# A change to a kernel

A Trainium2 kernel in raw Bass. Each change is traced through the code before it is run; then its result is given, and at the end why.

## The inputs

From the reference program:

~~~python
D_MODEL = 1024
BATCH = 1
SEQ = 128
DEPTH = 2
DEC_BATCH = 1
DEC_SEQ = 512
PAST_LEN = 128
GRID_W = 64
MIX_WIDTH = D_MODEL
CONV_CH = D_MODEL // 4
HYENA_CH = D_MODEL // 4
FOURIER_CH = D_MODEL // 4
HEAD_DIM = 64
N_Q_HEADS = (D_MODEL // 4) // HEAD_DIM
N_KV_HEADS = N_Q_HEADS // 2
Q_PER_KV = N_Q_HEADS // N_KV_HEADS
ATT_CH = N_Q_HEADS * HEAD_DIM
IN_COLS = 2 * CONV_CH + 3 * HYENA_CH + FOURIER_CH + (N_Q_HEADS + 2 * N_KV_HEADS) * HEAD_DIM
CONV_WIDTH = 31
SHORT_WIDTH = 3
HYENA_ORDER = 2
HYENA_EMB = 33
HYENA_FFN = 64
HYENA_DECAY_TARGET = 1e-2
HYENA_FAST_PCT = 0.3
HYENA_SLOW_PCT = 1.5
HYENA_SHIFT = 0.05
WINDOW = 128
ATT_BLOCK = 128
ROPE_BASE = 10000.0
N_GROUPS = 4
EXPERTS_PER_GROUP = 8
N_EXPERTS = N_GROUPS * EXPERTS_PER_GROUP
TOP_K = 2
D_EXPERT = 256
MOE_BLOCK = 256
N_MOD = 6
EPS = 1e-6
NEG_INF = -1e30
kernel_name = "hybrid_prefix_diffusion_trunk_step"
~~~

The reference program's inputs, by name, type and shape:

~~~text
x_prompt: float32 [1, 128, 1024]
x_sample: float32 [1, 512, 1024]
cache_k: float32 [1, 2, 128, 2, 64]
cache_v: float32 [1, 2, 128, 2, 64]
c: float32 [1, 1024]
c_ctx: float32 [1024]
ada_w: float32 [2, 1024, 6144]
ada_b: float32 [2, 6144]
norm1_g: float32 [2, 1024]
norm2_g: float32 [2, 1024]
w_in: float32 [2, 1024, 2048]
conv_dw_w: float32 [2, 31, 256]
conv_dw_b: float32 [2, 256]
conv_ln_g: float32 [2, 256]
conv_ln_b: float32 [2, 256]
hy_short_w: float32 [2, 3, 768]
hy_short_b: float32 [2, 768]
hy_fw1: float32 [2, 33, 64]
hy_fb1: float32 [2, 64]
hy_freq1: float32 [2, 64]
hy_fw2: float32 [2, 64, 64]
hy_fb2: float32 [2, 64]
hy_freq2: float32 [2, 64]
hy_fw3: float32 [2, 64, 1024]
hy_fb3: float32 [2, 1024]
hy_d: float32 [2, 2, 256]
attn_sink: float32 [2, 4]
w_out: float32 [2, 1024, 1024]
router_coarse_w: float32 [2, 1024, 4]
router_coarse_b: float32 [2, 4]
router_fine_w: float32 [2, 1024, 32]
router_fine_b: float32 [2, 32]
exp_gate: float32 [2, 32, 1024, 256]
exp_up: float32 [2, 32, 1024, 256]
exp_down: float32 [2, 32, 256, 1024]
norm_f_g: float32 [1024]
~~~

## The kernel

This version passes the check below. Parts that the changes do not touch are left out, as marked.

~~~python
import numpy as np
import concourse.bass as bass
from concourse import mybir
from contextlib import ExitStack
F32 = mybir.dt.float32
I32 = mybir.dt.int32
U32 = mybir.dt.uint32
ALU = mybir.AluOpType
ACT = mybir.ActivationFunctionType
AX = mybir.AxisListType
P = 128
D = 1024
KC = D // P
# ... lines 14 to 16 left out
DEPTH = 2
# ... lines 18 to 24 left out
NG, EPG, NE, FE = 4, 8, 32, 256
# ... lines 26 to 31 left out
HALF = D // 2
# ... lines 33 to 35 left out
NSTAT = NE - 2 * SLOTS
# ... lines 37 to 89 left out
def trunk(nc, io, out):
    ctx = ExitStack()
    with ctx:
# ... lines 93 to 119 left out
        ident, ones, mean_c, tri, mask_l, mask_r = [sq[:, i, :] for i in range(6)]
# ... lines 121 to 125 left out
        grow = sb("grow", [P, DEPTH, HALF])
# ... lines 127 to 192 left out
        fabs = [at(work, 3712, 2, 2, CH), at(work, 4096, 2, 2, CH)]
# ... lines 194 to 199 stand in the diff
        rtmp = at(work, 3072, 2, HALF)
# ... lines 201 to 212 left out
        gu_units = [[(0, 1), (3, 4), (6, 7)], [(0, 1), (3, 4), (6, 7), (9, 10)]]
# ... lines 214 to 239 left out
        before = kept(NT + 1, NE)
# ... lines 241 to 267 left out
        ps = ctx.enter_context(nc.psum_tensor("ps", [P, 8, 512], F32))
        G_dram = nc.dram_tensor("g_scratch", (DEPTH, 2, 2, 2, HALF), F32, kind="Internal").ap()
# ... lines 270 to 284 left out
        a_used = sem("a_used")
        row_ev = sem("row_ev")
        ada_t = sem("ada_t")
        mods_ok = sem("mods_ok")
# ... lines 289 to 356 left out
        hy_inv = sem("hy_inv")
        hy_zn = sem("hy_zn")
        gate_out = sem("gate_out")
# ... lines 360 to 413 left out
        per_layer = {s.num: n for s, n in (
            (a_used, 24), (row_ev, 3), (ada_t, 3), (mods_ok, 8), (par_ev, 3),
# ... lines 416 to 425 left out
            (hy_y, 6), (hy_inv, 4), (hy_zn, 4),
            (gate_out, 64), (gate_in, 32), (wo_mm, 10), (x_mid, 20), (hs_mm, 10), (hs_ev, 10),
            (hs_st[0], 48), (hs_st[1], 32), (ro_mm, 5), (ro_lg, 2), (ro_sub, 2), (ro_exp, 2), (ro_oh, 1), (ro_rank, 1), (ro_tab, 1),
            (ro_1h, 2), (ro_tm, 1), (ro_tok, 1), (ro_w, 1),
            (xg_in[0], 8 * NSTAT), (xg_in[1], 8 * NSTAT), (y_out[0], 8 * NSTAT - 16), (y_out[1], 8 * NSTAT - 16),
            (xt_mm, NSTAT), (xe_ok, NSTAT), (g_mm, NSTAT), (sg_ok, NSTAT), (hm_ok, NSTAT), (ht_mm, NSTAT),
            (he_ok, NSTAT), (y_mm, NSTAT), (ye_ok, NSTAT),
            *((s, 16) for s in yc_in), (yc_first, 5), (yc_sum, 10), (x_new, 5))}
        def nth(l, s, n):
            return per_layer[s.num] * l + n
        CONV_U, FOUR_U, ATT_U, HY_U, OUT_U = 0, 2, 3, 5, 8
# ... lines 437 to 443 stand in the diff
            return n % len(gu_units[l])
# ... lines 445 to 450 left out
        def gu_count(l, n):
            q = gu_slot(l, n)
            return w_count(l, OUT_U + q) + 32 * uses(l, gu_units, q, n + 1)
        def dn_count(l, n):
# ... lines 455 to 466 stand in the diff
            return before_[-1] + 1 if before_ else 0
# ... lines 468 to 489 left out
        def _(sp):
# ... lines 491 to 493 left out
            def ada_piece(p):
                l, b, k = p // 24, p % 24 // 8, p % 8
                if a_free(p):
                    sp.wait_ge(a_used, a_free(p))
                sp.dma_start(abuf(p, UNIT), io["ada_w"][l].rearrange("(p k) n -> p k n", k=KC)[:, k, UNIT * b:UNIT * (b + 1)]) \
                    .then_inc(a_sem(p), 16)
            def in_unit(l, j):
# ... lines 501 to 504 left out
                elif j == 6:
                    sp.wait_ge(fo_x, nth(l, fo_x, 5))
                elif j == 7:
# ... lines 508 to 513 stand in the diff
                if j == 0:
                    sp.wait_ge(at_mm, nth(l, at_mm, 5))
                else:
                    sp.wait_ge(hy_u, nth(l, hy_u, 2 * j + 1))
                if j == 3:
                    w = io["w_out"][l][3 * CH:4 * CH, :].rearrange("(g r d) n -> g d r n", g=2, r=2)
                    for g in range(2):
                        sp.dma_start(wbuf(OUT_U + j, 2, D)[g * HD:(g + 1) * HD], w[g]).then_inc(w_full[j % 4], 16)
                    return
                w = io["w_out"][l].rearrange("(i p) n -> p i n", p=P)
                sp.dma_start(wbuf(OUT_U + j, 2, D), w[:, 2 * j:2 * j + 2, :]).then_inc(w_full[j % 4], 16)
# ... lines 525 to 527 left out
            def half_turns(l):
                sp.wait_ge(at_ev, nth(l, at_ev, 6))
# ... lines 530 to 541 stand in the diff
            table(sq, "sq", const_in)
            sp.dma_start(X[:, 0:4, :], io["x_sample"][0].rearrange("(t p) d -> p t d", p=P)).then_inc(x_in, 16)
# ... lines 544 to 546 left out
            for p in range(8):
                ada_piece(p)
            for l in range(DEPTH):
# ... lines 550 to 552 left out
                    for dst, name in ((mix_p, "mix_p"), (mix_c, "mix_c"), (mix_s, "mix_s")):
                        table(dst, name, tab_in)
# ... lines 555 to 560 stand in the diff
                    for dst, name in ((rope, "rope"), (inv_p, "inv_p"), (iota, "iota")):
                        table(dst, name, tab_in)
                    for p in range(8, 18):
                        ada_piece(p)
# ... lines 565 to 568 left out
                if l == 0:
                    for p in range(18, 23):
                        ada_piece(p)
# ... lines 572 to 602 stand in the diff
                    sp.dma_start(units[u_], up[e]).then_inc(done, 16)
                def down_in(n, e, done):
                    sp.dma_start(units[dn_units[l][dn_slot(l, n)]], down[e]).then_inc(done, 16)
                def gate_up_next(n):
                    gate_up_in(n, l * NE + n, gu_sem(l, n) if n < NSTAT else d_wg[n % SLOTS])
                def down_next(n):
                    down_in(n, l * NE + n, dn_sem(l, n) if n < NSTAT else d_wd[n % SLOTS])
                gate = io["exp_gate"].rearrange("l e (p k) f -> (l e) p (k f)", k=KC)
                up = io["exp_up"].rearrange("l e (p k) f -> (l e) p (k f)", k=KC)
                down = io["exp_down"].rearrange("l e (p k) f -> (l e) p (k f)", k=2)
                ahead_g, ahead_d = len(gu_units[l]), len(dn_units[l])
                sp.wait_ge(hy_inv, nth(l, hy_inv, 4))
                gate_up_next(2)
                if l:
                    down_next(2)
# ... lines 618 to 624 stand in the diff
                if l:
                    sp.wait_ge(hs_mm, nth(l, hs_mm, 10))
                    gate_up_next(3)
                for n in range(NSTAT + SLOTS - ahead_d):
                    if n + ahead_d == NSTAT and l > 0:
                        sp.wait_ge(over_clear, l)
                    if n + ahead_g < NSTAT + SLOTS:
# ... lines 632 to 636 left out
                turns = sp.value_load(nturn[0:1, 0:1], min_val=SLOTS, max_val=(NBLK - NSTAT) // SLOTS)
                with sp.Fori(1, turns) as j:
                    for s in range(SLOTS):
                        e = sp.value_load(ebi[0:1, bass.ds(j * SLOTS + (s + NSTAT), 1)], min_val=0, max_val=NE - 1)
                        sp.wait_ge(d_g, j * SLOTS + (s - 1))
                        gate_up_in(NSTAT + s, l * NE + e, d_wg[s])
                        sp.wait_ge(d_y, j * SLOTS + (s - 1))
                        down_in(NSTAT + s, l * NE + e, d_wd[s])
# ... lines 645 to 650 left out
                    sp.wait_ge(d_yout[s], turns * 16 + 16)
# ... lines 652 to 660 stand in the diff
                    sp.sem_inc(over_clear)
# ... lines 662 to 668 left out
        def _(pool):
# ... lines 670 to 705 left out
            pool.memset(grow[:, :, :], 0.0).then_inc(set_up, 1)
            pool.memset(epsc[:, :], EPS).then_inc(set_up, 1)
            pool.wait_ge(set_up, 2)
            for l in range(DEPTH):
                for r0, name in ((0, "ada_b"), (6 * KC, "norm1_g"), (7 * KC, "norm2_g")):
                    src = io[name][l].rearrange("(r p) -> r p", p=P)
                    pool.dma_start(nbrow[l][r0:r0 + src.shape[0], :], src).then_inc(cond_in, 16)
# ... lines 713 to 721 left out
            pool.wait_ge(mods_ok, 3)
# ... lines 723 to 729 left out
            for l in range(DEPTH):
# ... lines 731 to 743 left out
                if l + 1 < DEPTH:
                    pool.wait_ge(kv_out, 32 * (l + 1))
                    pool.wait_ge(hy_zn, nth(l, hy_zn, 4))
# ... lines 747 to 762 left out
                for n in range(NSTAT):
# ... lines 764 to 766 left out
                    if n + SLOTS == NSTAT and l > 0:
                        pool.wait_ge(over_clear, l)
                    gather_rows(s, tabs[:, 0, n + SLOTS:n + SLOTS + 1], xg_in[s] if n + SLOTS < NSTAT else d_xg[s])
                    pool.wait_ge(ye_ok, nth(l, ye_ok, n + 1))
                    scatter_rows(s, tabs[:, 1, n:n + 1], y_out[s] if n + SLOTS < NSTAT else d_yout[s])
# ... lines 772 to 776 left out
                turns = pool.value_load(nturn[0:1, 0:1], min_val=SLOTS, max_val=(NBLK - NSTAT) // SLOTS)
                with pool.Fori(0, turns) as j:
                    for s in range(SLOTS):
# ... lines 780 to 783 left out
                        pool.tensor_copy(icol[:, s, 0:1], tabs[:, 0, bass.ds(j * SLOTS + (SLOTS + s + NSTAT), 1)])
                        pool.tensor_copy(icol[:, s, 1:2], tabs[:, 1, bass.ds(j * SLOTS + (s + NSTAT), 1)]).then_inc(d_ic, 1)
# ... lines 786 to 804 left out
        def _(pe):
            mm = nc.tensor.matmul
            tr = nc.tensor.transpose
            def ada(p):
                l, b, k = p // 24, p % 24 // 8, p % 8
                if k == 0 and p:
                    pe.wait_ge(row_ev, 3 * l + b)
                    pe.wait_ge(mods_ok, nth(l, mods_ok, (0, 3, 5)[b]))
                pe.wait_ge(a_sem(p), a_count(p))
                w = abuf(p, UNIT)
                for g in range(4):
                    last = mm(ps[32 * g:32 * g + 32, 5, :], c_act[:, k, :], w[:, 512 * g:512 * g + 512],
                              start=(k == 0), stop=(k == KC - 1))
                last.then_inc(a_used, 1)
            def ada_columns(l, b):
                pe.wait_ge(row_ev, 3 * l + b + 1)
                if b:
# ... lines 822 to 831 stand in the diff
                pe.wait_ge(fpar_in, 128 * (l + 1))
                tr(ps[0:FFN, b + 1, LP:LP + 4], frow[:, :], ident[0:4, 0:4])
# ... lines 834 to 875 left out
            def small_parameters(l):
# ... lines 877 to 879 left out
                for c in range(2):
                    tr(ps[:, b, c * ROWS:(c + 1) * ROWS], prm[:, c * P:(c + 1) * P], ident[0:ROWS, 0:ROWS])
                mm(ps[:, b, 104:144], ones[0:1, :], brow[:, :], start=True, stop=True)
                tr(ps[:, b, 144:272], ckv[:, 0, :], ident).then_inc(hy_lay, 1)
            def columns_of_x(l, n, t, banks):
                e = norm_event(l, n, t)
                pe.wait_ge(xn_ok, e + 1)
                rows = ycomb[t][:, 1, :] if l and n == 0 else xn[t % 2]
                for q in range(2):
                    for i in range(4):
                        k, dst = 4 * q + i, ps[:, banks[q], i * P:(i + 1) * P]
                        last = tr(dst, rows[:, k * P:(k + 1) * P], ident)
                    last.then_inc(n_mm, 1)
# ... lines 893 to 895 left out
            ada(0)
            filter_second(0)
            pe.wait_ge(cond_in, 224)
            for l in range(DEPTH):
                last = tr(ps[:, 4, 64 * l:64 * l + 64], nbrow[l], ident[0:64, 0:64])
            last.then_inc(ada_t, 1)
            for t in range(2):
                columns_of_x(0, 0, t, ((0, 1), (2, 3))[t % 2])
            ada(1)
# ... lines 905 to 907 left out
            for t in range(2, NT):
                pe.wait_ge(h_act, t - 1)
                pe.wait_ge(h_dve, t - 1)
                columns_of_x(0, 0, t, ((0, 1), (2, 3))[t % 2])
                filter_rows(0, 0, t)
                ada(t)
            filter_spectrum(0, 0, 0)
            ada(5)
            filter_spectrum(0, 0, 1)
            ada(6)
            filter_rest(0, 0)
            ada(7)
            ada_columns(0, 0)
            for l in range(DEPTH):
# ... lines 922 to 924 left out
                else:
                    pe.wait_ge(mods_ok, 3)
                pe.wait_ge(w_full[0], w_count(l, CONV_U))
                pe.wait_ge(w_full[1], w_count(l, CONV_U + 1))
                wc = [wbuf(CONV_U + h, 4, 512) for h in range(2)]
                for c in range(2):
                    for m in (2 + c, c):
                        for k in range(KC):
# ... lines 933 to 940 left out
                            place = 4 * (2 * c + (m < 2)) + k // 2
                            if l == 0 and k % 2 and 0 <= place - 1 < NT:
                                filter_rows(0, 1, place - 1)
                            elif l == 0 and k % 2 and place in (8, 10):
                                filter_spectrum(0, 1, place // 2 - 4)
                            elif l == 0 and k % 2 and place == 12:
# ... lines 947 to 952 stand in the diff
                w = wbuf(FOUR_U, KC, CH)
                pe.wait_ge(cv_glu, nth(l, cv_glu, 2))
                for t in range(NT):
# ... lines 956 to 966 stand in the diff
                for c in range(2):
                    for e in range(2):
# ... lines 969 to 972 left out
                        if l == 0:
                            ada(20 + 2 * c + e)
                for c in range(2):
                    mm(ps[:, 1 + c, 0:CH], fX[:, 4, c:CH:2], mix_p[:, 0, :], start=True, stop=True).then_inc(fo_a, 1)
                pe.wait_ge(w_full[3], w_count(l, ATT_U))
                pe.wait_ge(w_full[0], w_count(l, ATT_U + 1))
                wa = [wbuf(ATT_U + h, 4, 512) for h in range(2)]
                pe.wait_ge(fo_ae, nth(l, fo_ae, 6))
                for m, bank, col in ((0, 0, 0), (1, 1, 0), (2, 4, P)):
# ... lines 982 to 988 left out
                    if l == 0 and m == 0:
                        ada_columns(0, 2)
# ... lines 991 to 996 left out
                    last = mm(ps[:, 7, 0:256], hT[:, k, LS:T], wa[k // 4][:, k % 4, 256:512], start=(k == 0), stop=(k == KC - 1))
# ... lines 998 to 1004 stand in the diff
                        mm(ps[:, 3 + c, :], lhs, fA[:, c, q, 0:LS], start=(q == 0), stop=(q == 1))
# ... lines 1006 to 1013 left out
                for j in range(3):
                    pe.wait_ge(w_full[(HY_U + j) % 4], w_count(l, HY_U + j))
# ... lines 1016 to 1059 left out
                for i in range(NT):
                    lo, hi = max(i - 1, 0), min(i + 2, 4)
                    nk = 1 + hi - lo if i < 4 else 1
                    for h in range(4):
# ... lines 1064 to 1066 left out
                        for t in range(nk):
                            last = tr(ps[:, 4 + h % 2, t * P:(t + 1) * P], prob[:, h, t * P:(t + 1) * P], ident)
# ... lines 1069 to 1075 left out
                    for t in range(nk):
                        for kv in range(2):
                            if i == 4:
                                v = vtok[:, 4, kv * HD:(kv + 1) * HD]
                            elif t == 0:
# ... lines 1081 to 1089 left out
                for o in range(2):
                    for c in range(2):
                        if o:
                            pe.wait_ge(hy_zn, nth(l, hy_zn, c + 1))
                        for t in range(NT):
# ... lines 1095 to 1102 stand in the diff
                                  start=True, stop=True)
                    last.then_inc(hy_fz, 1)
                    for f in range(2):
                        for e in range(2):
                            for q in range(2):
                                for t in range(2):
                                    last = mm(ps[:, 2 * f + e, q * CH:(q + 1) * CH],
# ... lines 1110 to 1117 stand in the diff
                                if e == 0 and f == 0:
# ... lines 1119 to 1122 left out
                        for q in range(2):
# ... lines 1124 to 1131 stand in the diff
                    pe.wait_ge(w_full[j], w_count(l, OUT_U + j))
                wo = [wbuf(OUT_U + j, 2, D) for j in range(4)]
# ... lines 1134 to 1143 left out
                def rows_of_h(t):
                    for q in range(2):
                        for i in range(4):
                            last = tr(ps[:, 2 + q, i * P:(i + 1) * P], hT[:, 4 * q + i, t * P:(t + 1) * P], ident)
                        last.then_inc(hs_mm, 1)
                pe.wait_ge(par_in, 224 * (l + 1))
                if l == 0:
                    ada_columns(1, 0)
                for t in range(NT):
                    for h in range(2):
# ... lines 1154 to 1156 left out
                        for k in range(KC):
                            last = mm(ps[:, (4, 6, 7, 0)[n % 4], :], yT[:, k, t * P:(t + 1) * P],
# ... lines 1159 to 1174 stand in the diff
                            elif l == 0:
                                pe.wait_ge(mods_ok, nth(1, mods_ok, 3))
                            columns_of_x(l, 1, t - 1, (2, 3))
# ... lines 1178 to 1180 left out
                columns_of_x(l, 1, NT - 1, (7, 0))
# ... lines 1182 to 1196 left out
                def rows_in(s):
                    for k in range(4):
                        last = tr(ps[:, 0, k * P:(k + 1) * P], xg[:, s, k * P:(k + 1) * P], ident)
                    return last
                def gate_up(s, n):
                    w = [units[i].rearrange("p (k f) -> p k f", k=KC) for i in gu_units[l][gu_slot(l, n)]]
# ... lines 1203 to 1208 left out
                def hidden_in(s):
                    for k in range(2):
                        last = tr(ps[:, 2, k * BR:(k + 1) * BR], hid[BR:P, s, k:FE:2], ident[BR:P, BR:P])
# ... lines 1212 to 1221 left out
                for n in range(NSTAT):
# ... lines 1223 to 1226 left out
                    if l + 1 < DEPTH:
# ... lines 1228 to 1233 left out
                        elif n in (12, 13):
                            filter_spectrum(l + 1, 0, n - 12)
                        elif n == 14:
                            filter_rest(l + 1, 0)
                        elif 15 <= n < 15 + NT:
                            filter_rows(l + 1, 1, n - 15)
                        elif n in (20, 21):
                            filter_spectrum(l + 1, 1, n - 20)
                        elif n == 22:
                            filter_rest(l + 1, 1)
                        elif n == 24:
                            small_parameters(l + 1)
                    if n + 1 < NSTAT:
# ... lines 1247 to 1255 left out
                pe.wait_ge(ye_ok, nth(l, ye_ok, NSTAT))
                if l > 0:
                    pe.wait_ge(over_clear, l)
                turns = pe.value_load(nturn[0:1, 0:1], min_val=SLOTS, max_val=(NBLK - NSTAT) // SLOTS)
                pe.wait_ge(d_xg[0], 16)
                rows_in(0).then_inc(d_xt, 1)
                with pe.Fori(0, turns) as j:
                    for s in range(SLOTS):
# ... lines 1264 to 1266 left out
                        gate_up(s, NSTAT + s).then_inc(d_g, 1)
# ... lines 1268 to 1278 left out
                        down(s, NSTAT + s).then_inc(d_y, 1)
                pe.wait_ge(d_ye, turns * SLOTS + 1)
                if l + 1 < DEPTH:
# ... lines 1282 to 1284 left out
                    for t in range(NT):
                        e = norm_event(l + 1, 0, t)
# ... lines 1287 to 1293 stand in the diff
            def scaled_rows(l, n, t):
                act.wait_ge(st_dg, norm_event(l, n, t) + 1)
                rows = ycomb[t][:, 1, :] if l and n == 0 else xn[t % 2]
                A(rows, X[:, t, :], ACT.Copy, scale=stat[:, 2, n, t:t + 1]).then_inc(xn_ok, 1)
# ... lines 1298 to 1302 left out
            def modulate(l, n, t, bank):
                e = norm_event(l, n, t)
                g = 0 if t < 4 else 1
                act.wait_ge(n_mm, 2 * e + 1)
                for i in range(4):
                    last = A(hT[:, i, t * P:(t + 1) * P], ps[:, bank, i * P:(i + 1) * P], ACT.Identity,
                             scale=gain[:, l, n, i, g:g + 1], bias=mods[:, l, 2 * n, i, g:g + 1])
                last.then_inc(h_act, 1)
# ... lines 1311 to 1317 stand in the diff
            def filter_abs(l, o, t):
# ... lines 1319 to 1323 left out
            def filter_even(l, o, f):
# ... lines 1325 to 1328 left out
                A(ek[l][:, f, :, :], ps[:, FB, :].rearrange("p (q c) -> p q c", q=2), ACT.Copy).then_inc(hy_es, 1)
            def filter_store(l, o):
# ... lines 1331 to 1334 left out
                A(knew[:, :, 4, :], ps[:, FB, :].rearrange("p (q c) -> p q c", q=2), ACT.Copy).then_inc(hy_ke, 1)
# ... lines 1336 to 1346 left out
            def raw_rows(t):
                act.wait_ge(n_mm, 2 * t + 1)
                A(hT[:, 0:4, t * P:(t + 1) * P], ps[:, (0, 2)[t % 2], :].rearrange("p (k t) -> p k t", k=4), ACT.Copy).then_inc(h_act, 1)
# ... lines 1350 to 1371 left out
            ada_rows(0, 0)
            act.wait_ge(mods_ok, 3)
# ... lines 1374 to 1378 left out
            for l in range(DEPTH):
                for c in range(2):
# ... lines 1381 to 1383 left out
                    elif l == 0:
# ... lines 1385 to 1388 left out
                    act.wait_ge(cv_mm, nth(l, cv_mm, 2 * c + 1))
# ... lines 1390 to 1395 stand in the diff
                    ada_rows(0, 1)
                for t in range(NT):
                    act.wait_ge(fo_x, nth(l, fo_x, t + 1))
                    A(fX[:, t, :], ps[:, t, 0:CH], ACT.Copy).then_inc(fo_xe, 1)
                act.wait_ge(k_out, 32 * (l + 1))
                for c in range(2):
                    for e in range(2):
                        act.wait_ge(fo_a, nth(l, fo_a, 2 * c + e + 1))
                        A(feo[:, c, e, :, :], ps[:, (6, 7, 0, 3)[2 * c + e], :].rearrange("p (q t) -> p q t", q=2), ACT.Copy) \
                            .then_inc(fo_ae, 1)
                for c in range(2):
                    act.wait_ge(fo_a, nth(l, fo_a, 5 + c))
                    A(fA[:, c, :, LS:T], ps[:, 1 + c, 0:CH].rearrange("p (q t) -> p q t", q=2), ACT.Copy) \
                        .then_inc(fo_ae, 1)
                if l == 0:
                    ada_rows(0, 2)
                    act.wait_ge(ada_t, 3)
                for m in range(2):
                    act.wait_ge(at_mm, nth(l, at_mm, m + 1))
                    for (a, b), bank in ((GRP[0], m), (GRP[1], 2 + m)):
                        for h in range(2):
                            last = A(qraw[m * HD:(m + 1) * HD, h, a:b], ps[h * HD:(h + 1) * HD, bank, 0:b - a], ACT.Copy)
                        last.then_inc(at_ev, 1)
                act.wait_ge(at_mm, nth(l, at_mm, 3))
                A(kraw[:, 0:LS], ps[:, 4, :], ACT.Copy).then_inc(at_ev, 1)
                A(kraw[:, LS:T], ps[:, 2, P:2 * P], ACT.Copy).then_inc(at_ev, 1)
                act.wait_ge(at_mm, nth(l, at_mm, 4))
                A(vtok[:, 0:4, :], ps[:, 6, :].rearrange("p (t c) -> p t c", t=4), ACT.Copy).then_inc(at_ev, 1)
                act.wait_ge(at_mm, nth(l, at_mm, 5))
                A(vtok[:, 4, :], ps[:, 7, P:2 * P], ACT.Copy)
                A(kvo[:, :, :], ps[:, 7, 0:256].rearrange("p (q c) -> p q c", q=2), ACT.Copy).then_inc(at_ev, 1)
                for c in range(2):
                    act.wait_ge(fo_b, nth(l, fo_b, c + 1))
                    A(fm[:, c, 0:LS], ps[:, 3 + c, :], ACT.Copy)
                    A(fm[:, c, LS:T], ps[:, 5 + c, 0:LP], ACT.Copy).then_inc(fo_be, 1)
# ... lines 1431 to 1463 left out
                for i in range(NT):
                    nk = (3, 4, 4, 3, 1)[i]
                    for h in range(4):
# ... lines 1467 to 1469 left out
                        A(probT[:, h, 0:nk * P], ps[:, 4 + h % 2, 0:nk * P], ACT.Copy).then_inc(at_te, 1)
# ... lines 1471 to 1474 left out
                    A(yT[:, 6:8, i * P:(i + 1) * P], ps[:, 6, 0:2 * P].rearrange("p (q t) -> p q t", q=2), ACT.Copy) \
                        .then_inc(yd_ok, 1)
                for o in range(2):
                    for c in range(2):
                        act.wait_ge(hy_zt, nth(l, hy_zt, 2 * o + c + 1))
                        A(zs[:, 0:4, c * P:(c + 1) * P], ps[:, c, :].rearrange("p (t c) -> p t c", t=4), ACT.Copy)
                        A(zs[:, 4, c * P:(c + 1) * P], ps[:, 2 + c, 0:P], ACT.Copy).then_inc(hy_z, 1)
# ... lines 1482 to 1490 stand in the diff
                        if q == 0 and (l or t >= 2):
                            act.wait_ge(hs_st[t % 2], nth(l, hs_st[t % 2], 16 * (t // 2)))
                        A(htok[:, t % 2, :].rearrange("p (b k a) -> p k a b", b=KC, k=KC)[:, 4 * q:4 * q + 4, :, :],
                          ps[:, 2 + q, :].rearrange("p (k a b) -> p k a b", k=4, b=KC), ACT.Copy).then_inc(hs_ev, 1)
                    act.wait_ge(hs_ev, nth(l, hs_ev, 2 * t + 2))
                    act.dma_start(H_dram[t * P:(t + 1) * P, :], htok[:, t % 2, :]).then_inc(hs_st[t % 2], 16)
                for t in range(NT):
# ... lines 1498 to 1500 left out
                    statistics(l, 1, t, xn[t % 2])
# ... lines 1502 to 1512 stand in the diff
                act.wait_ge(ro_sub, nth(l, ro_sub, 2))
                A(emx[:, :], ediff[:, :], ACT.Exp).then_inc(ro_exp, 1)
                if l + 1 < DEPTH:
                    act.wait_ge(hy_zn, nth(l, hy_zn, 4))
# ... lines 1517 to 1520 left out
                def rows_out(s):
                    return A(xe[:, s, :, :], ps[:, 0, :].rearrange("p (k t) -> p k t", k=4), ACT.Copy)
                act.wait_ge(xt_mm, nth(l, xt_mm, 1))
                rows_out(0).then_inc(xe_ok, 1)
                for n in range(NSTAT):
# ... lines 1526 to 1528 left out
                    if n + 1 < NSTAT:
# ... lines 1530 to 1534 left out
                    A(ye[:, s, :], ps[:, 3, :], ACT.Copy).then_inc(ye_ok, 1)
                    if l + 1 < DEPTH:
                        if n == 3:
                            filter_sine(l + 1, 0)
                        elif n == 5:
                            filter_sine(l + 1, 1)
                        elif 6 <= n < 6 + NT:
                            filter_abs(l + 1, 0, n - 6)
                        elif n in (12, 13):
                            filter_even(l + 1, 0, n - 12)
                        elif n == 14:
                            filter_store(l + 1, 0)
                        elif 15 <= n < 15 + NT:
                            filter_abs(l + 1, 1, n - 15)
                        elif n in (20, 21):
                            filter_even(l + 1, 1, n - 20)
                        elif n == 22:
# ... lines 1552 to 1555 left out
                turns = act.value_load(nturn[0:1, 0:1], min_val=SLOTS, max_val=(NBLK - NSTAT) // SLOTS)
                act.wait_ge(d_xt, 1)
                rows_out(0).then_inc(d_xe, 1)
                with act.Fori(0, turns) as j:
                    for s in range(SLOTS):
# ... lines 1561 to 1566 left out
                        A(ye[:, s, :], ps[:, 3, :], ACT.Copy).then_inc(d_ye, 1)
# ... lines 1568 to 1571 left out
                def weigh(t):
                    act.wait_ge(yc_in[t], nth(l, yc_in[t], 16))
                    A(ycomb[t][:, 0, :], ycomb[t][:, 0, :], ACT.Copy, scale=wgt[0][:, t:t + 1]).then_inc(yc_first, 1)
                weigh(0)
                weigh(1)
                for t in range(NT + 2):
                    if t + 2 < NT:
                        weigh(t + 2)
# ... lines 1580 to 1586 stand in the diff
        @block.vector
        def _(dve):
# ... lines 1589 to 1602 left out
            def modulate(l, n, t, bank):
                e = norm_event(l, n, t)
                g = 0 if t < 4 else 1
                dve.wait_ge(n_mm, 2 * e + 2)
                for i in range(4):
                    last = V.tensor_scalar(hT[:, 4 + i, t * P:(t + 1) * P], ps[:, bank, i * P:(i + 1) * P],
                                           gain[:, l, n, 4 + i, g:g + 1], mods[:, l, 2 * n, 4 + i, g:g + 1], ALU.mult, ALU.add)
                last.then_inc(h_dve, 1)
            def add_bias(l, slot_, part, src):
                V.tensor_tensor(mods[:, l, slot_, :, :], src, bc(nb[:, l, part, :], 2), ALU.add).then_inc(mods_ok, 1)
            def norm_gain(l, n, ready):
# ... lines 1614 to 1625 stand in the diff
                    for part in range(2):
                        add_bias(l, part, part, src[:, 2 * part:2 * part + 2, :, 0:2])
                else:
                    src = ps[:, 5, 0:256].rearrange("p (q j r) -> p j q r", q=4, j=2)
                    add_bias(l, b + 1, b + 2, src[:, :, :, 0:2])
                if b != 1:
                    norm_gain(l, b // 2, 2 if b == 0 else 7)
# ... lines 1633 to 1707 left out
            conditioning(0, 0)
            for l in range(DEPTH):
# ... lines 1710 to 1729 left out
                    small_parameters(0)
# ... lines 1731 to 1738 stand in the diff
                                            prmT[:, c, R_DWB:R_DWB + 1], ALU.mult, ALU.add).then_inc(cv_tap, 1)
# ... lines 1740 to 1810 left out
                for o in range(2):
# ... lines 1812 to 1842 left out
                    for c in range(2):
                        dve.wait_ge(hy_inv, nth(l, hy_inv, 2 * o + c + 1))
# ... lines 1845 to 1850 left out
                        V.tensor_tensor(u[c], u[c], u[2 + 2 * o + c], ALU.mult).then_inc(hy_zn, 1)
# ... lines 1852 to 1859 left out
                def choose(a, b):
# ... lines 1861 to 1894 left out
                    if b == NT:
# ... lines 1896 to 1914 stand in the diff
                choose(EARLY, NT)
# ... lines 1916 to 1956 left out
                step(V.tensor_scalar(nturn[:, 1:2], cum[:, NE - 1:NE], float(NE - NSTAT + 1), None, ALU.add))
# ... lines 1958 to 1974 left out
                for n in range(NSTAT):
# ... lines 1976 to 1980 left out
                    if l + 1 < DEPTH:
                        if n == 2:
                            filter_sine(l + 1, 0)
                        elif n == 4:
                            filter_sine(l + 1, 1)
                        elif 6 <= n < 6 + NT:
# ... lines 1987 to 1989 left out
                        elif n in (12, 13):
                            filter_sums(l + 1, 0, n - 12)
                        elif n == 14:
                            filter_norm(l + 1, 0)
                        elif 15 <= n < 15 + NT:
                            filter_window(l + 1, 1, n - 15)
                        elif n in (20, 21):
                            filter_sums(l + 1, 1, n - 20)
                        elif n == 22:
                            filter_norm(l + 1, 1)
                        elif n == 24:
# ... lines 2001 to 2003 left out
                turns = dve.value_load(nturn[0:1, 0:1], min_val=SLOTS, max_val=(NBLK - NSTAT) // SLOTS)
# ... lines 2005 to 2014 left out
                for t in range(NT + 2):
# ... lines 2016 to 2024 left out
                    if t < NT:
                        dve.wait_ge(yc_sum, nth(l, yc_sum, 2 * t + 1))
# ... lines 2027 to 2033 stand in the diff
                            dve.wait_ge(tab_in, 160)
# ... lines 2035 to 2060 left out
~~~

## The check

Each version is built for the chip and then run in the instruction-level simulator with its race detector on. The run must end, and the outputs must be finite and agree with the reference within bounds. A version can fail by a data race, a semaphore race, a deadlock, NaN or inf, wrong values, a read of memory that it has not written, or a refusal by the build. The simulator fills memory that was never written with NaN and refuses most reads of bytes that still belong to an earlier tile.

## Change 1, to the kernel above

~~~diff
--- before.py
+++ after.py
@@ -194,6 +194,7 @@
         fsum = [at(work, 4736, 2, 2, CH), at(work, 5120, 2, 2, CH)]
         FB = 6
         adarow = at(work, 7168, HALF)
+        adarow_l = [adarow, grow[:, 0, :]]
         nbrow = [at(work, 5760 + l * P, P)[0:8 * KC, :] for l in range(DEPTH)]
         xn = [at(work, 2048, D), at(work, 6144, D)]
         g1b = at(work, 0, 2, D)
@@ -437,7 +438,8 @@
         def wbuf(j, *dims):
             return at(ring[:, j % 4, :], 0, *dims)
         def w_count(l, j):
-            return 16 * (2 + 3 * l + j // 4) + 16 * ((j % 4 == 3) * l + (j == OUT_U + 3)) + l * 32 * uses(0, gu_units, j % 4, NSTAT)
+            return 16 * (2 + 3 * l + j // 4) + 16 * ((j % 4 == 3) * l + (j == OUT_U + 3)) + l * 32 * uses(0, gu_units, j % 4, NSTAT) \
+                + 16 * l * apos[32:40].count(j % 4)
         def uses(l, slots, q, n):
             return len([i for i in range(n) if i % len(slots[l]) == q])
         def gu_slot(l, n):
@@ -455,12 +457,15 @@
             q = dn_slot(l, n)
             earlier = 16 * l * uses(0, dn_units, q, NSTAT) if q < SLOTS else 16 * apos.count(4)
             return earlier + 16 * uses(l, dn_units, q, n + 1)
-        apos = [(4, 5, 0, 1, 2, 3)[p] if p < 6 else 4 if 24 <= p < 32 else 4 + p % 2 for p in range(24 * DEPTH)]
+        apos = [(4, 5, 0, 1, 2, 3)[p] if p < 6 else 4 if 24 <= p < 32 or p >= 40 else 2 + p % 2 if p in (34, 35)
+                else 4 + p % 2 for p in range(24 * DEPTH)]
         def abuf(p, *dims):
             return at(ring[:, apos[p], :], 0, *dims)
         def a_sem(p):
             return w_full[apos[p]] if apos[p] < 4 else a_full[apos[p] - 4]
         def a_count(p):
+            if p >= 32 and apos[p] < 4:
+                return w_count(1, apos[p]) - 16 - 16 * apos[p:40].count(apos[p]) + 16
             return 16 * (apos[:p].count(apos[p]) + 1)
         def a_free(p):
             before_ = [n for n in range(p) if apos[n] == apos[p]]
@@ -508,6 +513,8 @@
                     sp.wait_ge(at_mm, nth(l, at_mm, 5))
                 elif l == 0:
                     sp.wait_ge(a_used, 3 + j)
+                elif j in (2, 3):
+                    sp.wait_ge(a_used, 33 + j)
                 w = io["w_in"][l].rearrange("(k p) n -> p k n", p=P)
                 sp.dma_start(wbuf(j, k1 - k0, n), w[:, k0:k1, lo:lo + n]).then_inc(w_full[j % 4], 16)
             def out_unit(l, j):
@@ -530,12 +537,12 @@
                 sp.wait_ge(cv_glu, nth(l, cv_glu, 2))
                 for b in range(4):
                     sp.dma_start(qkrot[32 * b:32 * b + 32, :, :], qkraw[32 * (b ^ 1):32 * (b ^ 1) + 32, :, 0:LS]).then_inc(at_rot, 16)
-            def gates_out(l):
-                sp.wait_ge(mods_ok, nth(l, mods_ok, 8))
-                for r in range(2):
-                    for g in range(2):
-                        sp.dma_start(G_dram[l, r, g], grow[64 * r + g:64 * r + 64:32, l, :]).then_inc(gate_out, 16)
+            def gates_out(l, r):
+                sp.wait_ge(mods_ok, nth(l, mods_ok, (5, 8)[r]))
+                for g in range(2):
+                    sp.dma_start(G_dram[l, r, g], grow[64 * r + g:64 * r + 64:32, l, :]).then_inc(gate_out, 16)
             def gate_rows(l, r, dst):
+                sp.wait_ge(gate_out, nth(l, gate_out, 32 * r + 32))
                 src = G_dram[l, r].rearrange("(a g) h c -> a (g h c)", a=1).to_broadcast([P, 2 * D])
                 sp.dma_start(dst.rearrange("p g d -> p (g d)"), src).then_inc(gate_in, 16)
             table(feat, "feat", const_in)
@@ -555,6 +562,8 @@
                 in_unit(l, 2)
                 in_unit(l, 3)
                 if l > 0:
+                    ada_piece(38)
+                    ada_piece(39)
                     table(mix_s, "mix_s", tab_in)
                     table(inv_s, "inv_s", tab_in)
                 if l == 0:
@@ -572,31 +581,24 @@
                 in_unit(l, 6)
                 if l == 0:
                     ada_piece(23)
-                    ada_piece(24)
+                ada_piece(24 + 16 * l)
                 half_turns(l)
                 in_unit(l, 7)
                 out_unit(l, 0)
                 out_unit(l, 1)
                 out_unit(l, 2)
-                gates_out(l)
+                gates_out(l, 0)
                 sp.wait_ge(hy_u, nth(l, hy_u, 7))
                 spectra(l, 0)
                 out_unit(l, 3)
-                if l == 0:
-                    ada_piece(25)
-                    ada_piece(26)
+                ada_piece(25 + 16 * l)
+                ada_piece(26 + 16 * l)
                 sp.wait_ge(hy_y, nth(l, hy_y, 3))
                 spectra(l, 1)
-                if l == 0:
-                    for p in range(27, 33):
-                        ada_piece(p)
+                for p in range(27, 32):
+                    ada_piece(p + 16 * l)
                 sp.wait_ge(hy_y, nth(l, hy_y, 6))
-                sp.wait_ge(gate_out, nth(l, gate_out, 64))
                 gate_rows(l, 0, g1b)
-                if l == 0:
-                    sp.wait_ge(hy_zn, nth(l, hy_zn, 4))
-                    for p in range(33, 48):
-                        ada_piece(p)
                 def gate_up_in(n, e, done):
                     g, u_ = gu_units[l][gu_slot(l, n)]
                     sp.dma_start(units[g], gate[e]).then_inc(done, 16)
@@ -618,7 +620,8 @@
                 sp.wait_ge(wo_mm, nth(l, wo_mm, 10))
                 gate_up_next(0)
                 down_next(0)
-                sp.wait_ge(a_used, 24 * DEPTH)
+                gates_out(l, 1)
+                sp.wait_ge(a_used, 32 + 16 * l)
                 gate_up_next(1)
                 down_next(1)
                 gate_rows(l, 1, g2b)
@@ -652,9 +655,13 @@
                 yrow = Y_dram.rearrange("(t p k) d -> t p (k d)", p=P, k=TOPK)
                 for t in range(NT):
                     sp.dma_start(ycomb[t].rearrange("p k d -> p (k d)"), yrow[t]).then_inc(yc_in[t], 16)
+                    if l + 1 < DEPTH and t:
+                        ada_piece(31 + t)
                 if l + 1 < DEPTH:
                     in_unit(l + 1, 0)
                     in_unit(l + 1, 1)
+                    ada_piece(36)
+                    ada_piece(37)
                 if l + 1 < DEPTH:
                     sp.wait_ge(over_done, 4 * (l + 1))
                     sp.sem_clear(over_range)
@@ -822,10 +829,10 @@
                     pe.wait_ge(mods_ok, nth(l, mods_ok, (0, 4, 6)[b]))
                 for q in range(4):
                     if b == 0:
-                        last = tr(ps[:, (4, 2)[l], q * P:(q + 1) * P], adarow[:, q * P:(q + 1) * P], ident)
+                        last = tr(ps[:, (4, 2)[l], q * P:(q + 1) * P], adarow_l[l if b else 0][:, q * P:(q + 1) * P], ident)
                     else:
                         r = 64 if b == 1 else 0
-                        last = tr(ps[:, 5, 64 * q:64 * q + 64], adarow[r:r + 64, q * P:(q + 1) * P], ident[r:r + 64, r:r + 64])
+                        last = tr(ps[:, 5, 64 * q:64 * q + 64], adarow_l[l if b else 0][r:r + 64, q * P:(q + 1) * P], ident[r:r + 64, r:r + 64])
                 last.then_inc(ada_t, 1)
             def filter_first(l):
                 b = FB
@@ -947,6 +954,8 @@
                                 filter_rest(0, 1)
                             if l == 0 and k % 4 == 3:
                                 ada(8 + place // 2)
+                            elif l and k == KC - 1 and place in (3, 7):
+                                ada(38 + place // 4)
                 if l == 0:
                     small_parameters(0)
                 pe.wait_ge(w_full[2], w_count(l, FOUR_U))
@@ -956,11 +965,10 @@
                     for k in range(KC):
                         last = mm(ps[:, t, 0:CH], hT[:, k, of_tile(t)], w[:, k, :], start=(k == 0), stop=(k == KC - 1))
                     last.then_inc(fo_x, 1)
-                    if l == 0:
-                        if t == 0:
-                            ada_columns(0, 1)
-                        else:
-                            ada(15 + t)
+                    if t == 0:
+                        ada_columns(l, 1)
+                    elif l == 0:
+                        ada(15 + t)
                 pe.wait_ge(tab_in, 112 + 32 * l)
                 pe.wait_ge(par_ev, 3 * (l + 1))
                 pe.wait_ge(fo_xe, nth(l, fo_xe, 5))
@@ -998,7 +1006,7 @@
                 last.then_inc(at_mm, 1)
                 pe.wait_ge(fo_ac, nth(l, fo_ac, 4))
                 pe.wait_ge(at_ev, nth(l, at_ev, 8))
-                pe.wait_ge(mods_ok, 8 * (l + 1))
+                pe.wait_ge(mods_ok, nth(l, mods_ok, (8, 5)[l]))
                 for c in range(2):
                     for q in range(2):
                         lhs = mix_c[:, c, q * P:(q + 1) * P]
@@ -1095,8 +1103,7 @@
                             bank, col = (c, t * P) if t < 4 else (2 + c, 0)
                             last = tr(ps[:, bank, col:col + P], u[c][:, of_tile(t)], ident)
                         last.then_inc(hy_zt, 1)
-                    if l == 0:
-                        ada(24 + 4 * o)
+                    ada(24 + 16 * l + 4 * o)
                     pe.wait_ge(hy_z, nth(l, hy_z, 2 * (o + 1)))
                     for q in range(2):
                         last = mm(ps[:, 4, q * CH:(q + 1) * CH], fwd_p[:, 0, q * LP:(q + 1) * LP], zs[:, 4, :],
@@ -1110,8 +1117,7 @@
                                               fwd_s[:, 2 * e + t, q * CH + f * P:q * CH + (f + 1) * P], zs[:, 2 * e + t, :],
                                               start=(t == 0), stop=(t == 1))
                         last.then_inc(hy_fz, 1)
-                    if l == 0:
-                        ada(25 + 4 * o)
+                    ada(25 + 16 * l + 4 * o)
                     for c in range(2):
                         for e in range(2):
                             for f in range(2):
@@ -1124,8 +1130,7 @@
                             last = mm(ps[:, (4, 3)[c], 0:P], yspec[:, q, 4, c * P:(c + 1) * P], inv_p[:, q, :],
                                       start=(q == 0), stop=(q == 1))
                         last.then_inc(hy_inv, 1)
-                        if l == 0:
-                            ada(26 + 4 * o + c)
+                        ada(26 + 16 * l + 4 * o + c)
                 pe.wait_ge(hy_zn, nth(l, hy_zn, 4))
                 pe.wait_ge(ya_ok, nth(l, ya_ok, 4))
                 for j in range(4):
@@ -1159,16 +1164,8 @@
                                       wo[k // 2][:, k % 2, h * HALF:(h + 1) * HALF], start=(k == 0), stop=(k == KC - 1))
                             if k == KC - 1:
                                 last.then_inc(wo_mm, 1)
-                            if l == 0 and k % 4 == 3:
-                                place = 2 * n + k // 4
-                                if 1 <= place <= 8:
-                                    ada(31 + place)
-                                elif place == 9:
-                                    ada_columns(1, 1)
-                                elif 10 <= place <= 17:
-                                    ada(30 + place)
-                                elif place == 18:
-                                    ada_columns(1, 2)
+                        if l and n == 0:
+                            ada_columns(1, 2)
                         if h == 0 and t >= 1:
                             if t >= 2:
                                 pe.wait_ge(hs_ev, nth(l, hs_ev, 2 * (t - 1)))
@@ -1287,7 +1284,9 @@
                         if t >= 2:
                             pe.wait_ge(h_act, e - 1)
                             pe.wait_ge(h_dve, e - 1)
-                        columns_of_x(l + 1, 0, t, ((4, 5), (6, 7))[t % 2])
+                        columns_of_x(l + 1, 0, t, ((0, 1), (2, 3))[t % 2])
+                        for p in ((), (32,), (33, 34), (35,), (36, 37))[t]:
+                            ada(p)
         @block.scalar
         def _(act):
             A = nc.scalar.activation
@@ -1311,7 +1310,7 @@
             def ada_rows(l, b):
                 act.wait_ge(a_used, 24 * l + 8 * b + 8)
                 r0, r1 = ((0, P), (64, P), (0, 64))[b]
-                A(adarow[r0:r1, :], ps[r0:r1, 5, :], ACT.Copy).then_inc(row_ev, 1)
+                A(adarow_l[l if b else 0][r0:r1, :], ps[r0:r1, 5, :], ACT.Copy).then_inc(row_ev, 1)
             def filter_sine(l, n):
                 act.wait_ge(hy_phase, 2 * l + n + 1)
                 A((h1, h2)[n][l][0:FFN, :], fa_[l][0:FFN, :], ACT.Sin).then_inc(hy_sine, 1)
@@ -1390,6 +1389,8 @@
                     A(sig[:, c, 0:LS], ps[:, 2 + c, :], ACT.Sigmoid).then_inc(cv_sig, 1)
                 if l == 0:
                     filter_store(0, 1)
+                else:
+                    ada_rows(1, 1)
                 act.wait_ge(cv_mm, nth(l, cv_mm, 4))
                 A(sig[:, :, LS:T], ps[:, 4, 2 * P:4 * P].rearrange("p (c t) -> p c t", c=2), ACT.Sigmoid).then_inc(cv_sig, 1)
                 if l == 0:
@@ -1482,9 +1483,8 @@
                     for f in range(2):
                         act.wait_ge(hy_fz, nth(l, hy_fz, 3 * o + 2 + f))
                         A(ez[:, f, :, :], ps[:, 2 * f, :].rearrange("p (q c) -> p q c", q=2), ACT.Copy).then_inc(hy_ez, 1)
-                if l == 0:
-                    act.wait_ge(hy_inv, nth(l, hy_inv, 4))
-                    ada_rows(1, 0)
+                act.wait_ge(hy_inv, nth(l, hy_inv, 4))
+                ada_rows(1, 2 * l)
                 def store_rows(t):
                     for q in range(2):
                         act.wait_ge(hs_mm, nth(l, hs_mm, 2 * t + q + 1))
@@ -1502,11 +1502,9 @@
                     scaled_rows(l, 1, t)
                     if t:
                         store_rows(t - 1)
-                    if l == 0 and t == 1:
-                        ada_rows(1, 1)
+                    if t == 0:
+                        act.wait_ge(mods_ok, nth(l, mods_ok, 8))
                     modulate(l, 1, t, 2 if t < NT - 1 else 7)
-                    if l == 0 and t == 3:
-                        ada_rows(1, 2)
                 store_rows(NT - 1)
                 act.wait_ge(ro_sub, nth(l, ro_sub, 1))
                 A(gexp[:, :, :], gt[:, :, :], ACT.Exp).then_inc(ro_exp, 1)
@@ -1580,7 +1578,7 @@
                     if l + 1 < DEPTH and 1 <= t <= NT:
                         scaled_rows(l + 1, 0, t - 1)
                     if l + 1 < DEPTH and t >= 2:
-                        modulate(l + 1, 0, t - 2, (4, 6)[t % 2])
+                        modulate(l + 1, 0, t - 2, (0, 2)[t % 2])
                     if t < NT:
                         act.wait_ge(x_new, nth(l, x_new, t + 1))
                         statistics(l + 1, 0, t, ycomb[t][:, 1, :])
@@ -1614,12 +1612,14 @@
                 dve.wait_ge(mods_ok, nth(l, mods_ok, ready))
                 V.scalar_tensor_tensor(out=gain[:, l, n, :, :], in0=mods[:, l, 2 * n + 1, :, :], scalar=1.0,
                                        in1=bc(nb[:, l, 6 + n, :], 2), op0=ALU.add, op1=ALU.mult).then_inc(mods_ok, 1)
+            def gate_row(l, b):
+                r0 = 0 if b == 1 else 64
+                dve.wait_ge(a_used, 24 * l + 8 * b + 8)
+                V.tensor_tensor(grow[r0:r0 + 64, l, :], grow[r0:r0 + 64, l, :], ps[r0:r0 + 64, 5, :], ALU.add) \
+                    .then_inc(mods_ok, 1)
             def conditioning(l, b):
-                if b:
-                    r0 = 0 if b == 1 else 64
-                    dve.wait_ge(a_used, 24 * l + 8 * b + 8)
-                    V.tensor_tensor(grow[r0:r0 + 64, l, :], grow[r0:r0 + 64, l, :], ps[r0:r0 + 64, 5, :], ALU.add) \
-                        .then_inc(mods_ok, 1)
+                if b and (l, b) != (1, 2):
+                    gate_row(l, b)
                 dve.wait_ge(ada_t, 3 * l + b + 2)
                 if b == 0:
                     src = ps[:, (4, 2)[l], :].rearrange("p (q j r) -> p j q r", q=4, j=4)
@@ -1731,8 +1731,8 @@
                 dve.wait_ge(cv_glu, nth(l, cv_glu, 2))
                 dve.wait_ge(par_ev, 3 * (l + 1))
                 for j in range(TAPS):
-                    if l == 0 and j in (3, 18):
-                        conditioning(0, 1 if j == 3 else 2)
+                    if j == 3 or j == 18 and l == 0:
+                        conditioning(l, 1 if j == 3 else 2)
                     for c in range(2):
                         if j == 0:
                             V.tensor_scalar(acc[:, c, :], glu[:, c, j:j + CONV], prmT[:, c, j:j + 1],
@@ -1896,19 +1896,19 @@
                         last.then_inc(ro_oh, 1)
                 V.memset(both[:, NT, :], 0.0)
                 step(V.memset(before[:, 0, :], 0.0))
+                if l:
+                    gate_row(1, 2)
                 dve.wait_ge(gate_in, nth(l, gate_in, 16))
                 for t in range(NT):
                     if t == NT - 1:
                         choose(0, EARLY)
                     residual(t, 0)
-                    if l == 0 and t == 0:
-                        conditioning(1, 0)
-                    if l == 0 and t == 2:
-                        conditioning(1, 1)
+                    if t == 0:
+                        conditioning(1, 2 * l)
+                    if t == 1:
+                        dve.wait_ge(mods_ok, nth(l, mods_ok, 8))
                     if t:
                         modulate(l, 1, t - 1, 3)
-                    if l == 0 and t == 4:
-                        conditioning(1, 2)
                     residual(t, 1)
                     root(l, 1, t).then_inc(st_dg, 1)
                 modulate(l, 1, NT - 1, 0)
@@ -2027,7 +2027,7 @@
                         V.tensor_tensor(ycomb[t][:, 0, :], ycomb[t][:, 0, :], g2b[:, t // 4, :], ALU.mult).then_inc(yc_sum, 1)
                     if l + 1 < DEPTH:
                         if t >= 2:
-                            modulate(l + 1, 0, t - 2, (5, 7)[t % 2])
+                            modulate(l + 1, 0, t - 2, (1, 3)[t % 2])
                     elif 1 <= t <= NT:
                         i = t - 1
                         if i == 0:
~~~

### Trace

1. Hunks in order.
- `adarow_l` adds `grow[:, 0, :]` as the layer-1 row buffer.
- `w_count` gains `16*l*apos[32:40].count(j % 4)`.
- `apos`/`a_count`: pieces 34 and 35 go to ring slots 2 and 3, and 40 to 47 go to slot 4.
- `in_unit` 2 and 3 of layer 1 wait on `a_used`.
- `gates_out` is split by gate. `gate_rows` waits on `gate_out` itself.
- SP issues pieces 32 to 47 later, from the layer-0 tail through the layer-1 hyena stage.
- PE: row choice, `ada(38)`/`ada(39)` in conv, `ada_columns(1,1)` in Fourier, `ada(40..47)` in hyena, `ada_columns(1,2)` after n=0, and tail banks 0 to 3 plus `ada(32..37)`.
- ACT: `ada_rows` placements, a `mods_ok` wait, tail banks (0,2).
- DVE: `gate_row`, `conditioning` placements, tail banks (1,3).

2. Slots. p=32→4, 33→5, 34→2, 35→3, 36→4, 37→5, 38→4, 39→5, 40..47→4. `a_free`: 32 needs `a_used` 32, 36 needs 33, 37 needs 34, 38 needs 37, 39 needs 38, 40 needs 39, 41 needs 41, 47 needs 47. From 36 on, each names the previous reader of that slot. Slots 2 and 3 last held expert weights of layer 0. SP passes `sp.wait_ge(d_yout[s], turns * 16 + 16)` before the `ycomb` loads, and a finished scatter implies finished matmuls, so the overwrite is ordered.

3. Counts on `w_full`. Slot 2: layer 0 ends at w_count(0,10)=16*4=64 plus expert loads U. Piece 34 brings 80+U. w_count(1,2)=16*5+U+16=96+U, and `a_count(34)` = 96+U-16-16+16 = 80+U. Slot 3: layer 0 ends at 64+16=80, with no gate/up slot 3 in layer 0. Piece 35 gives 96, w_count(1,3)=80+16+16=112, and `a_count(35)`=96. Both agree. `in_unit(1,2)` waits `a_used` 35, meaning ada(34) is done, and `in_unit(1,3)` waits 36.

4. Tail of layer 0. PE runs ada(32) after t=1, (33,34), (35), (36,37). ada(32) has k=0 and waits `row_ev` 4 and `mods_ok` 8+3=11. `row_ev` is 3 from layer 0 plus `ada_rows(1,0)`; `conditioning(1,0)` adds two biases and a gain, reaching 11. SP issues pieces 32 to 35 behind the `ycomb` loads of tiles 1 to 4, then units 0 and 1, then pieces 36 and 37 behind 33 and 34. PE needs nothing SP issues after these, so no cycle forms.

5. Tail banks. Columns go to (0,1),(2,3). ACT reads (0,2) and DVE (1,3) with the same parity of t-2. Expert results in bank 3 are out by `pe.wait_ge(d_ye, turns * SLOTS + 1)`; earlier stages precede that last copy. Bank 5 accumulates ada(32..39) while modulate no longer reads it. The conv that follows writes banks 0 to 3; its `h_act` waits lie in left-out lines. Layer 0 already uses those same column banks before conv.

6. Conv, layer 1. `place` with k=7 is 3 for c=0,m=2 and 7 for c=0,m=0, giving ada(38) and ada(39) once each; k=7 occurs once per place. `ada_rows(1,1)` waits `a_used` 40. It writes grow[64:128, 0]. The old reader is the DMA of `gates_out(0,1)`; `gate_rows(0,1)` waited `gate_out` 64 for it, SP then issued pieces, and PE then raised `a_used`. That chain closes the overwrite.

7. Columns. `ada_columns(1,1)` waits `row_ev` 5 and `mods_ok` 12. `gate_row(1,1)` at tap 3 gives 12 and depends only on conv results and `a_used` 40. `conditioning` then waits `ada_t` 3+1+2=6: count 1+3+1+1=6. The bias gives 13. PE's `nth(l, mods_ok, (8, 5)[l])` is 13 before bank 5 is reused by `fo_b`. ACT reads partitions 64:128 and DVE 0:64 of bank 5, which are different quadrants; the Trainium skill (PSUM) lets these go together.

8. Hyena, layer 1. ada(40) waits `row_ev` 5 and `mods_ok` 13, both met. Piece 41 follows `out_unit(3)`, 42 waits `a_used` 42, and 43 to 47 follow `hy_y` 3, which DVE raises from `hy_fz` reached after ada(41). No loop. ada(47) brings `a_used` 48.

9. End of layer 1. `gate_row(1,2)` waits 48, giving `mods_ok` 14, and stands before the `gate_in` wait. `ada_rows(1,2)` gives `row_ev` 6. PE's `ada_columns(1,2)` needs 6 and 14, after n=0, and `ada_t` becomes 7 as `conditioning` needs (3+2+2). Then 15 and 16. ACT and DVE wait 16 before the first modulate, and `norm_gain` waits 15. DVE has finished residual(0,0), which needs only n=0, before this. wo banks are 4,6,7,0, so bank 5 stays free.

10. Gates. `gates_out(l,0)` needs count 5 (13 in layer 1) and reads grow rows 0:64; `gate_rows(l,0)` waits 32. `gates_out(l,1)` needs 8 (16) and comes after `wo_mm` 10. By then DVE can reach 16 without SP. The total stays 64 per layer.

11. Can `down_next(2)` in layer 1 disturb piece 47? `dn_count` uses `16 * apos.count(4)` for slot 2, so its semaphore appears to be `a_full[0]`, also used by piece 47. SP issues it after `hy_inv` 4, which precedes ada(47). Nothing printed waits for piece 47's landing first. The Trainium skill on DMA warns that two DMAs in flight on one semaphore can meet a wait early. However, the original has the same shape: `gate_up_next(2)` after `hy_inv` 4 raises `w_full[2]`, while PE only later waits for `out_unit(2)`. That shape was accepted, though its older DMA was issued much earlier, so this remains the main open risk. The memory of unit 8 seems to lie outside the ring: `gate_up_next(1)`/`down_next(1)`, not slot 2, wait for `a_used`. Its address is left out.

12. `c_act` must live until layer 1's hyena; its allocation is left out, and no printed line overwrites it. `grow` is its own tensor, zeroed before use.

13. Forecast. Counts, banks and slot reuse agree through every stage. The riskiest new access is the layer-1 use of `a_full[0]` with piece 47 and the slot-2 down load. If the check objects there, it is a semaphore race. The riskiest new memory write, grow[:, 0, :], is closed by the `gate_out` 64 wait in `gate_rows`. A pass is the more likely result.

Verdict before the run: it passes the check (chance of passing: 60 in 100).

### Result

The version failed with a semaphore race.

~~~text
SemaphoreRace: PE (I-4731) waits for semaphore $112 a_full0 >= 464, which can be met by SP (I-479) (incremented it to 464) and also by SP (I-486) (incremented it to 480): on hardware the wait may pass after either.
~~~

## Trying a fix

Step 11 left this risk open: 29 pieces on slot 4 make 464, which `ada(47)` awaits; layer 1's `down_next(2)` makes 480. `hy_inv` 4 precedes that wait. SP needs `a_used` 48, raised by `ada(47)`; waiting just before this load suffices.

~~~diff
--- before.py
+++ after.py
@@ -617,4 +617,5 @@
                 gate_up_next(2)
                 if l:
+                    sp.wait_ge(a_used, 24 * DEPTH)
                     down_next(2)
                 sp.wait_ge(wo_mm, nth(l, wo_mm, 10))
~~~

The increment to 480 then follows the wait for 464, because `a_used` 48 comes from the matmuls behind it. Piece 47 is already issued, and PE reaches `ada(47)` without needing the held load, so no cycle appears. No count or address changes. The remaining risk is a fault later in layer 1 that this stop hid, mainly in the new placement of `gate_row(1, 2)` and `ada_columns(1, 2)`; their printed counts agree, so a pass is likely. Chance of passing: 77 in 100.

The patched version passed the check.

The run confirms that ordering `down_next(2)` behind `a_used` 48 removes the report and that nothing behind it fails the check; the patched version was not run on a chip. The patch cures the fault. It gives up the overlap of that one load with `ada(47)`. In layer 1 the later `sp.wait_ge(a_used, 32 + 16 * l)` now asks again for the same 48. That `down_next(2)` raises `a_full[0]` is read from `16 * apos.count(4)` in `dn_count` and from the message's step to 480; the body of `dn_sem` is not printed.

## Why change 1 failed

For a wait for at least a count, an increment that it did not count but that could meet it in place of a counted one is safe only when ordered after the wait or after the increments that it counted. The increment to 480 is ordered after neither: `hy_inv` 4 is raised before PE's wait for 464, and nothing printed that SP waits for shows that piece 47 has landed.

In the kernel before the change, all 48 pieces were consumed in layer 0, before `sp.wait_ge(a_used, 24 * DEPTH)` let SP go on to layer 1.

A chip is exposed too (not run): the Trainium skill's DMA page says that completions of two DMAs in flight on one semaphore can fill each other's count, so PE could read the last piece partly landed.

The trace in hindsight. Step 11 reached the right pair, "also used by piece 47", and the right order, "which precedes ada(47)", then discounted it with "the original has the same shape". That comparison used `w_full[2]` and depended on `gu_sem`, whose body is not printed. It did not compare the same semaphore in the old code, where no ada wait was left when layer 1 called `down_next(2)`.

The changed `sp.wait_ge(a_used, 32 + 16 * l)` asks for 48 in layer 1 only after `down_next(2)`, so it does not order that load.

Step 11 also never computed the two counts. `a_free(47)` = 47 further shows that piece 47 is issued only after `ada(46)`, close to the load. Step 13 named the race as the main risk and still forecast a pass. Step 11's guess that the unit's memory lies outside the ring stays unproved, since its address is not printed.

Step 8 is wrong that `hy_fz` is "reached after ada(41)": the three increments of `hy_fz` for `o` = 0 stand before `ada(25 + 16 * l + 4 * o)`. This slip did not cause the failure.

To carry over. When a change moves loads or the waits on them, list for each wait the increments of its semaphore that it does not count, and see that each is ordered after the wait or after the increments that it counts. An event just before the wait is not enough unless it is itself ordered after those counted increments.
